# A change to a kernel

A Trainium2 kernel in Tile. Each change is traced through the code before it is run; then its result is given, and at the end why.

## The inputs

From the reference program:

~~~python
D_MODEL = 1024
BATCH = 1
SEQ = 512
DEPTH = 1
GRID_W = 64
CTX_LEN = 256
N_MOD = 6
EPS = 1e-6
NEG_INF = -1e30
D_MIX = D_MODEL
NA_HEAD_DIM = 64
D_NA = D_MIX // 2
NA_HEADS = D_NA // NA_HEAD_DIM
NA_WIN_H = 8
NA_WIN_W = 16
RPB_H = 2 * NA_WIN_H - 1
RPB_W = 2 * NA_WIN_W - 1
D_HY = D_MIX // 4
HY_ORDER = 2
HY_SHORT = 3
HY_EMB = 33
HY_FILT = 64
HY_FAST_DECAY = 0.3
HY_SLOW_DECAY = 1.5
HY_TARGET = 1e-2
D_CF = D_MIX - D_NA - D_HY
CF_KERNEL = 31
D_IN = 3 * D_NA + (HY_ORDER + 1) * D_HY + 2 * D_CF
N_EXPERTS = 16
EC_CAPACITY = 2
EXPERT_FF = 2 * D_MODEL
kernel_name = 'hybrid_na_hyena_conformer_ecmoe_dit'
~~~

The reference program's inputs, by name, type and shape:

~~~text
x: float32 [1, 512, 1024]
c: float32 [1, 1024]
ctx: float32 [1, 256, 1024]
c_ctx: float32 [1024]
w_mod: float32 [1, 1024, 6144]
b_mod: float32 [1, 6144]
norm1_g: float32 [1, 1024]
norm2_g: float32 [1, 1024]
w_in: float32 [1, 1024, 2816]
na_rpb: float32 [1, 8, 15, 31]
hy_short_w: float32 [1, 3, 768]
hy_short_b: float32 [1, 768]
hy_filt_w1: float32 [1, 33, 64]
hy_filt_b1: float32 [1, 64]
hy_filt_freq: float32 [1, 64]
hy_filt_w2: float32 [1, 64, 64]
hy_filt_b2: float32 [1, 64]
hy_filt_w3: float32 [1, 64, 1024]
hy_bias_d: float32 [1, 2, 256]
cf_dw_w: float32 [1, 31, 256]
cf_dw_b: float32 [1, 256]
cf_ln_g: float32 [1, 256]
cf_ln_b: float32 [1, 256]
w_out: float32 [1, 1024, 1024]
router_w: float32 [1, 1024, 16]
expert_w1: float32 [1, 16, 1024, 2048]
expert_w3: float32 [1, 16, 1024, 2048]
expert_w2: float32 [1, 16, 2048, 1024]
final_norm_g: float32 [1024]
~~~

## The kernel

This version passes the check below. Parts that the changes do not touch are left out, as marked.

~~~python
import math
from collections import deque
from contextlib import ExitStack
import concourse.bass as bass
import concourse.tile as tile
from concourse import mybir
from concourse._compat import with_exitstack
FT = mybir.dt.float32
FR = mybir.dt.float32r
I32 = mybir.dt.int32
U32 = mybir.dt.uint32
AF = mybir.ActivationFunctionType
OP = mybir.AluOpType
AX = mybir.AxisListType
PSUM = bass.MemoryType.PSUM
D = 1024
S = 512
NCTX = 256
E = 16
CAP = 64
FF = 2048
EPS = 1e-6
NU = 21
RPBW = 63
P1 = {}
_n = 0
for _name, _w in (("c", 8), ("cc", 8), ("n1", 8), ("n2", 8), ("sw", 18), ("sb", 6), ("cw", 62), ("cb", 2),
                  ("lg", 2), ("lb", 2), ("rw", 128), ("fw1", 64), ("fw2", 128), ("fb", 3)):
    P1[_name] = slice(_n, _n + _w)
    _n += _w
P1N = _n
C1 = {}
_n = 0
for _name, _w in (("id", 128), ("mask", 96)):
    C1[_name] = slice(_n, _n + _w)
    _n += _w
C1N = _n
KB = [0, 8, 24, 32]
TYPE = [0, 1, 1, 2]
OFF = [15, 7, -1]
@with_exitstack
def hybrid_kernel(ctx: ExitStack, tc: tile.TileContext, a, out: bass.AP):
    nc = tc.nc
    small = ctx.enter_context(tc.tile_pool(name="small", bufs=1))
    big = ctx.enter_context(tc.tile_pool(name="big", bufs=NU))
    work = ctx.enter_context(tc.tile_pool(name="work", bufs=9))
    psum = ctx.enter_context(tc.tile_pool(name="psum", bufs=2, space=PSUM))
    used = [0]
    ready = {}
    limit = [12]
    def U(name, dt=FT):
        used[0] += 1
        assert used[0] <= NU, name
        return big.tile([128, 2048], dt, name=name, tag="U")
    loads = deque()
    def pump(keep=0):
        while loads and loads[0] is not None and used[0] < NU - keep and len(ready) < limit[0]:
            loads.popleft()()
    def free(k=1, keep=0):
        used[0] -= k
        pump(keep)
    def free_only(k=1):
        used[0] -= k
    def psA(name="psA"):
        return psum.tile([128, 512], FT, name=name, tag="A", bufs=4)
    def psT(name="psT"):
        return psum.tile([128, 512], FT, name=name, tag="T", bufs=2)
    def psY(name="psY"):
        return psum.tile([128, 512], FT, name=name, tag="Y", bufs=2)
    def W(name="w", dt=FT):
        return work.tile([128, 514], dt, name=name, tag="w")[:, 0:512]
    mm = nc.tensor.matmul
    alt = [0]
    def copy(out_, in_):
        alt[0] ^= 1
        if alt[0]:
            nc.scalar.activation(out_, in_, AF.Copy)
        else:
            nc.vector.tensor_copy(out_, in_)
    p1 = small.tile([128, P1N], FT, name="p1")
    nc.scalar.dma_start(p1, a["p1"])
    c1 = small.tile([128, C1N], FT, name="c1")
    nc.scalar.dma_start(c1, a["c1"])
    ident = c1[:, C1["id"]]
    bmod = small.tile([32, 512], FT, name="bmod", tag="s2")
    nc.scalar.dma_start(bmod, a["bmod"])
    eps = small.tile([128, 1], FT, name="eps")
    nc.vector.memset(eps, EPS)
    ones = small.tile([128, 128], FT, name="ones")
    nc.vector.memset(ones, 1.0 / 256.0)
    g1bc = small.tile([128, D], FT, name="g1bc")
    A1 = small.tile([128, 2, 8], FT, name="A1")
    B1 = small.tile([128, 2, 8], FT, name="B1")
    A2 = small.tile([128, 8], FT, name="A2")
    B2 = small.tile([128, 8], FT, name="B2")
    rwA = small.tile([128, 8, 32], FT, name="rwA")
    nc.vector.memset(rwA, 0.0)
    rsum = small.tile([128, 16], FT, name="rsum")
# ... lines 99 to 102 left out
    rwB = small.tile([128, 16], FT, name="rwB")
    def small_t(name, n, dt=FT, bufs=4):
        return work.tile([128, n], dt, name=name, tag=name, bufs=bufs)
    def rsqrt_mean(dst, ss, n):
        v = small_t("rv", n)
        t = small_t("rt", n)
        y = small_t("ry", n, I32)
        nc.vector.tensor_scalar(v, ss, 1.0 / D, EPS, op0=OP.mult, op1=OP.add)
        nc.vector.tensor_scalar(y, v.bitcast(I32), -0.5, 1597463007.0, op0=OP.mult, op1=OP.add)
        nc.vector.tensor_scalar(v, v, -0.5, None, op0=OP.mult)
        yf = y.bitcast(FT)
        for i in range(3):
            if n == 1:
                nc.vector.scalar_tensor_tensor(t, yf, v, yf, op0=OP.mult, op1=OP.mult)
            else:
                nc.vector.tensor_mul(t, yf, yf)
                nc.vector.tensor_mul(t, t, v)
            nc.vector.scalar_tensor_tensor(dst if i == 2 else yf, t, 1.5, yf, op0=OP.add, op1=OP.mult)
    x = a["x"].rearrange("(b p) d -> p b d", p=128)
    def load(key, src, view=lambda t: t):
        def go():
            t = U("ld")
            nc.sync.dma_start(view(t), src)
            ready[key] = t
        loads.append(go)
    def take(key):
        while key not in ready:
            assert loads and used[0] < NU, key
            go = loads.popleft()
            if go is not None:
                go()
        return ready.pop(key)
    def load_x(tag, i):
        def go():
            t = U("ld")
            nc.sync.dma_start(t.rearrange("p (b d) -> p b d", b=2), x[:, 2 * i:2 * i + 2])
            ready[tag, i] = t
        loads.append(go)
    v512 = lambda t: t.rearrange("p (k n) -> p k n", n=512)
    def load_dz():
        t = U("ld")
        nc.sync.dma_start(t[0:33, 1024:1536], a["zt"])
        nc.sync.dma_start(t[0:1, 1536:2048], a["drow"])
        nc.sync.dma_start(t[:, :1024].rearrange("p (j n) -> p j n", n=256),
                          a["decay"].rearrange("(j p) n -> p j n", p=128))
        ready["dz"] = t
    loads.append(load_dz)
    load_x("x", 0)
    def load_w3():
        t = U("ld")
        nc.sync.dma_start(t[0:64, :1024], a["fw3"])
        nc.sync.dma_start(t[64:128, :1024], a["fw3"])
        ready["fw3"] = t
    loads.append(load_w3)
    load_x("x", 1)
    def load_wm(g, k):
        c0 = 512 * ADA_C0[g]
        if g < 2:
            load(("wm", g, k), a["w_mod"][k * 128:(k + 1) * 128, c0:c0 + 2048])
        else:
            load(("wm", g, k), a["w_mod"][k * 256:(k + 1) * 256, c0:c0 + 1024].rearrange("(k p) n -> p k n", p=128),
                 lambda t: t.rearrange("p (k n) -> p k n", n=1024))
    ADA_C0 = [0, 4, 8, 10]
    def load_win(c, u):
        n, c0 = CH[c]
        w_in = a["w_in"][:, c0:c0 + n]
        kk = 2048 // n
        load(("win", c, u), w_in[u * kk * 128:(u + 1) * kk * 128].rearrange("(k p) n -> p k n", p=128),
             lambda t: t.rearrange("p (k n) -> p k n", n=n))
    CH = {"cf": (512, 2304), "hy0": (512, 1536), "hy1": (256, 2048), "q": (512, 0), "k": (512, 512), "v": (512, 1024)}
    for k in range(8):
        load_wm(0, k)
        if k == 3:
            load("dft", a["dft"].rearrange("(j p) f -> p j f", p=128), v512)
    load_win("cf", 0)
    load_win("cf", 1)
    load_wm(1, 0)
    load_win("hy1", 0)
    for k in range(1, 8):
# ... lines 182 to 184 left out
        if k == 5:
            load("wf", a["wf"].rearrange("(j p) m f -> p j (m f)", p=128), lambda t: t.rearrange("p (j n) -> p j n", n=1024))
    load_win("hy0", 1)
    load("wi", a["wi"].rearrange("(j p) m t -> p j (m t)", p=128), v512)
    for k in range(4):
        load_wm(2, k)
    load("ctx", a["ctx"].rearrange("(j p) d -> p j d", p=128), lambda t: t.rearrange("p (k n) -> p k n", n=1024))
    for c in "qvk":
        if c != "q":
            loads.append(None)
        load_win(c, 0)
        load_win(c, 1)
    loads.append(None)
    for u in (1, 0):
        for n in range(2):
            load(("wo", n, u), a["w_out"][u * 512:(u + 1) * 512, n * 512:(n + 1) * 512].rearrange("(k p) n -> p k n", p=128),
                 v512)
            if u and not n:
                load_x("xr", 0)
                load_x("xr", 1)
    for e in range(E):
        for k in range(8):
            load(("w1", e, k), a["w1"][e, k * 128:(k + 1) * 128, :])
            load(("w3", e, k), a["w3"][e, k * 128:(k + 1) * 128, :])
        if e == 0:
            for k in range(4):
                load_wm(3, k)
        for j in range(8):
            load(("w2", e, j), a["w2"][e, j * 256:(j + 1) * 256].rearrange("(k p) n -> p k n", p=128),
                 lambda t: t.rearrange("p (k n) -> p k n", n=1024))
    def norm_rows(src, n, dst, ss, name):
        for i in range(n):
            nc.scalar.activation(dst[i], src[i], AF.Square, accum_out=ss[:, i:i + 1])
        rs = small.tile([128, n], FT, name=name)
        rsqrt_mean(rs, ss[:, :n], n)
        for i in range(n):
            nc.vector.tensor_scalar(dst[i], src[i], rs[:, i:i + 1], None, op0=OP.mult)
    xa = [take(("x", 0)), take(("x", 1))]
    ss = small.tile([128, 4], FT, name="ssx")
    xn = [U("xn0"), U("xn1")]
    pump(8)
    half = lambda t, i: t[:, i * D:(i + 1) * D]
    norm_rows([half(xa[b // 2], b % 2) for b in range(4)], 4, [half(xn[b // 2], b % 2) for b in range(4)], ss, "rsx")
    free_only(2)
    hr = [U("hr0"), U("hr1")]
    def transpose_rows(src, n, dst, ncol):
        for i in range(n):
            for k4 in range(2):
                p = psT("pT")
                for k in range(4):
                    nc.tensor.transpose(p[:, k * 128:(k + 1) * 128],
                                        src[i][:, (4 * k4 + k) * 128:(4 * k4 + k + 1) * 128], ident)
                copy(dst(k4, i), p.rearrange("p (k n) -> p k n", n=128) if n == 2 else
                     p.rearrange("p (k r c) -> p k r c", r=2, c=64))
    transpose_rows([half(xn[b // 2], b % 2) for b in range(4)], 4,
                   lambda k4, b: v512(hr[k4]).rearrange("p k (c r) -> p k r c", r=8)[:, :, 2 * b:2 * b + 2], 512)
    free_only(2)
    sc2 = small.tile([128, 2, 8], FT, name="sc2")
    nc.scalar.activation(sc2.rearrange("p v k -> p (v k)"), p1[:, 0:16], AF.Silu)
    SC = small.tile([128, 8, 32], FT, name="SC")
# ... lines 245 to 250 left out
    TWO_PI = 2 * math.pi
    C_HI = 6.28125
    C_MID = float(int((TWO_PI - C_HI) * 2 ** 21)) / 2 ** 21
    C_LO = TWO_PI - C_HI - C_MID
    MAGIC = 12582912.0
    def filt_layer(dst, w, rhs, b):
        m = dst.shape[0]
        ps = psA("pF")
# ... lines 259 to 302 left out
    K = []
# ... lines 304 to 317 left out
    def adaln(g):
        ncol, c0 = ADA[g]
        ps = psY("pM")
# ... lines 321 to 339 left out
        def bcast(dst, i, m):
            q = psY("pB")
            for j, r in enumerate(i):
                mm(q[m * j:m * j + m], ident[pr, r:r + 1].to_broadcast([32 * ncol, m]), row[pr], start=True, stop=True)
            copy(dst, q)
# ... lines 345 to 351 left out
        mT = work.tile([128, 4, 8], FT, name="mT", tag="mT", bufs=2)
# ... lines 353 to 355 left out
        def ab(dst, j, v, gain):
            d = dst.rearrange("p (j b) -> p j b", j=2)
            if gain is None:
                nc.vector.tensor_copy(d, m4[:, j:j + 2, v])
            else:
                nc.vector.scalar_tensor_tensor(d, m4[:, j:j + 2, v], 1.0, gain.rearrange("p (j b) -> p j b", j=2),
                                               op0=OP.add, op1=OP.mult)
# ... lines 363 to 370 left out
        else:
# ... lines 372 to 377 left out
            nc.vector.tensor_scalar(rwB, q[:, 0:16], -1.0, None, op0=OP.mult)
        yield
    ADA_KEEP = [6, 5, 5, 3]
    ADA = [(4, 0), (4, 4), (2, 8), (2, 10)]
    sm, df = filt_out()
    for _ in adaln(0):
        pass
    def modulate_split(src, n, v, name):
        nu = (8 * n) // 2048
        hi = [U(name + "h", FR) for _ in range(nu)]
        lo = [U(name + "l", FR) for _ in range(nu)]
        per = 2048 // n
        at = lambda t, k: t[k // per].rearrange("p (k n) -> p k n", n=n)[:, k % per]
        for k in range(8):
            nc.vector.tensor_scalar(src(k), src(k), A1[:, v, k:k + 1], B1[:, v, k:k + 1], op0=OP.mult, op1=OP.add)
            nc.scalar.activation(at(hi, k), src(k), AF.Copy)
            nc.vector.tensor_sub(at(lo, k), src(k), at(hi, k).bitcast(FT))
        return (lambda k: at(hi, k)), (lambda k: at(lo, k))
    hh, hl = modulate_split(lambda k: v512(hr[k // 4])[:, k % 4], 512, 0, "h")
    free_only(2)
    spectrum(sm, df)
    pump(6)
    def split(raw, keep):
        hi = U("wh", FR)
        lo = U("wl", FR)
        for i in range(4):
            s = slice(i * 512, (i + 1) * 512)
            nc.scalar.activation(hi[:, s], raw[:, s], AF.Copy)
            nc.gpsimd.tensor_sub(lo[:, s], raw[:, s], hi[:, s].bitcast(FT))
        free(1, keep)
        return hi, lo
    def mm3(ps, l, r, start, stop):
        mm(ps, l[0], r[0], start=start, stop=False)
        mm(ps, l[0], r[1], start=False, stop=False)
        mm(ps, l[1], r[0], start=False, stop=stop)
    mixh, mixl = {}, {}
    def mix_alloc(i):
        mixh[i] = U(f"mixh{i}", FR)
        mixl[i] = U(f"mixl{i}", FR)
    def mix_store(i, k, src):
        h = v512(mixh[i])[:, k]
        nc.scalar.activation(h, src, AF.Copy)
        nc.vector.tensor_sub(v512(mixl[i])[:, k], src, h.bitcast(FT))
    glu = U("glu")
    ycv = U("ycv")
    glt = [glu[:, i * 1024:i * 1024 + 542] for i in range(2)]
    yc = [v512(ycv)[:, i] for i in range(2)]
    tr = lambda t: t.rearrange("p (r c) -> p c r", r=8)
    cr = lambda t: t.rearrange("p (c r) -> p c r", r=8)
    for i in range(2):
        nc.vector.memset(glt[i][:, 0:15], 0.0)
        nc.vector.memset(glt[i][:, 527:542], 0.0)
    cw = p1[:, P1["cw"]].rearrange("p (i k) -> p i k", i=2)
    sig = {}
    def evac_cf(m, ps):
        if m >= 2:
            sig[m - 2] = W("sig")
            nc.scalar.activation(sig[m - 2], ps, AF.Sigmoid)
        else:
            nc.vector.tensor_mul(tr(glt[m][:, 15:527]), cr(ps), cr(sig[m]))
    def conv_cf():
        for i in range(2):
            nc.vector.tensor_scalar(yc[i], glt[i][:, 0:512], cw[:, i, 0:1],
                                    p1[:, P1["cb"].start + i:P1["cb"].start + i + 1], op0=OP.mult, op1=OP.add)
            for j in range(1, 31):
                nc.vector.scalar_tensor_tensor(yc[i], glt[i][:, j:j + 512], cw[:, i, j:j + 1], yc[i],
                                               op0=OP.mult, op1=OP.add)
                if j % 2 == 0:
                    yield
    def ln_cf():
        ps = psY("pL")
# ... lines 449 to 451 left out
        for i in range(2):
            nc.vector.tensor_sub(yc[i], yc[i], ps)
            sq.append(W("sq"))
            nc.scalar.activation(sq[i], yc[i], AF.Square)
        yield
        ps = psY("pL")
        for i in range(2):
# ... lines 459 to 461 left out
        nc.scalar.activation(sd, ps, AF.Sqrt, bias=eps)
# ... lines 463 to 473 left out
    def evac_hy(i, ps):
# ... lines 475 to 478 left out
        u = work.tile([128, 514], FT, name="u", tag="w")
# ... lines 480 to 487 left out
    def hyena():
# ... lines 489 to 492 left out
        for o in range(2):
# ... lines 494 to 511 left out
            Y = U("Y")
# ... lines 513 to 548 left out
    HALF = [slice(0, 64), slice(64, 128)]
    def evac_q(m, ps):
        if m % 2 == 0:
            Q.append(U("Q", FR))
        for s in range(2):
            r, o = HALF[s], HALF[1 - s]
            c = slice((2 * (m % 2) + s) * 512, (2 * (m % 2) + s + 1) * 512)
            nc.scalar.activation(Q[-1][r, c], ps[r], AF.Copy, scale=-0.125)
            nc.vector.scalar_tensor_tensor(Q[-1][o, c], ps[r], -0.125, Q[-1][r, c].bitcast(FT), op0=OP.mult, op1=OP.subtract)
    def dup_k(hi, lo, ps):
        for s in range(2):
            r, o = HALF[s], HALF[1 - s]
            nc.scalar.activation(hi[s][r], ps[r], AF.Copy)
            nc.scalar.activation(hi[s][o], ps[r], AF.Copy)
            nc.vector.tensor_sub(lo[r], ps[r], hi[s][r].bitcast(FT))
    def evac_k(m, ps):
        t = KK[m]
        dup_k([t[:, 0:512], t[:, 512:1024]], t[:, 1024:1536], ps)
    def evac_v(b, ps):
        if b == 0:
            kv["v"] = U("v")
        copy(v512(kv["v"])[:, b], ps)
    PKEEP = [11]
    PK = [2, 4, 2, 1]
    def project(c, ntile, evac, order=None, ctx_part=None, keep=0):
        n, _ = CH[c]
# ... lines 575 to 577 left out
        parts = []
# ... lines 579 to 603 left out
    def drive(main, *bg):
        bg = [b for b in bg if b is not None]
        for _ in main:
            for b in list(bg):
                if next(b, "end") == "end":
                    bg.remove(b)
        return bg
    def finish(*gens):
        for g in gens:
            for _ in g:
                pass
# ... lines 615 to 623 left out
    def ctx_prep():
# ... lines 625 to 628 left out
        ssc = small.tile([128, 2], FT, name="ssc")
# ... lines 630 to 642 left out
    finish(ctxp, hyg)
    def ctx_k(parts):
        ch, cl = kv["hc"]
        KK.extend([U("KK", FR) for _ in range(4)])
        kv["kcl"] = U("kcl", FR)[:, 0:1024].rearrange("p (m n) -> p m n", n=256)
        for m2 in range(2):
            ps = psA("pC").rearrange("p (m n) -> p m n", n=256)
            for mi in range(2):
# ... lines 651 to 656 left out
                dup_k([t[:, 1536:1792], t[:, 1792:2048]], kv["kcl"][:, m], ps[:, mi])
    def ctx_v(parts):
        ch, cl = kv["hc"]
        for j in range(2):
            ps = psA("pC")
            s = slice(j * 128, (j + 1) * 128)
            for kg in range(8):
                hi, lo = parts[kg // 4]
                mm3(ps, (ch(kg)[:, s], cl(kg)[:, s]), (hi[:, kg % 4], lo[:, kg % 4]), kg == 0, kg == 7)
                if kg == 3:
                    yield
            copy(vc[:, j], ps)
            yield
# ... lines 670 to 674 left out
    mask = c1[:, C1["mask"]].rearrange("p (t n) -> p t n", t=3)
    rp = a["rpb"]
    TM = {}
    def build_tm(hp):
        TM[hp] = U("tm").rearrange("p (n w) -> p n w", w=256)
        nc.gpsimd.memset(TM[hp][:, 6], 0.0)
        for s in range(2):
            g = W("g")[:, 0:8 * RPBW]
            src = bass.AP(tensor=rp.tensor, offset=rp.offset + (2 * hp + s) * 15 * RPBW,
                          ap=[[1, 16], [RPBW, 8], [1, 7 * RPBW + 48]])
            nc.gpsimd.dma_start(g[:, 0:7 * RPBW + 48], src)
            gv = g.rearrange("p (r w) -> p w r", w=RPBW)
            for t in range(3):
                nc.gpsimd.tensor_sub(TM[hp][:, 2 * t + s].rearrange("p (j r) -> p j r", r=8),
                                     mask[:, t, :, None].to_broadcast([128, 32, 8]),
                                     gv[:, 46 - OFF[t]:(14 - OFF[t] if OFF[t] < 15 else None):-1, ::-1])
    parts = []
    for u in range(2):
        parts.append([t.rearrange("p (k n) -> p k n", n=512) for t in split(take(("win", "k", u)), 5)])
    ctx_k(parts)
    free_only(2)
    build_tm(0)
    loads.popleft()
    pump()
    wov = {}
    def load_wo(n, u, keep):
        hi, lo = split(take(("wo", n, u)), keep)
        wov[n, u] = (v512(hi), v512(lo))
    pss = [psA("pP") for _ in range(4)]
    for u in range(2):
        for m in range(4):
            s = slice(m * 128, (m + 1) * 128)
            for k in range(4):
                hi, lo = parts[u]
                mm3(pss[m], (hi[:, k, s], lo[:, k, s]), (hh(4 * u + k), hl(4 * u + k)), u + k == 0, u + k == 4)
            if u:
                evac_k(m, pss[m])
        if u == 0:
            free_only(2)
            load_wo(0, 1, 2)
    free(6, 4)
    vodd = U("vodd")
    vv = v512(kv["v"])
    vo = v512(vodd)
    for i in range(3):
        nc.gpsimd.dma_start(vo[0:64, i], vv[64:128, i])
        nc.gpsimd.dma_start(vo[64:128, i], vv[0:64, i + 1])
    mix_alloc(0)
    def out_part(n):
        for b in range(4):
            ps = psA("pX")
            for k in range(4):
                mm3(ps, [v512(m[1])[:, k, 128 * b:128 * b + 128] for m in (mixh, mixl)],
                    [w[:, k] for w in wov[n, 1]], k == 0, k == 3)
                yield
            s = slice(n * 512, (n + 1) * 512)
            t = W("t")
            nc.vector.tensor_mul(t, ps, g1bc[:, s])
            nc.gpsimd.tensor_add(xblk(b)[:, s], xblk(b)[:, s], t)
    xblk = lambda b: xr[b // 2][:, (b % 2) * D:(b % 2 + 1) * D]
    tok = small.tile([128, 4], FT, name="tok")
    nc.gpsimd.iota(tok, pattern=[[128, 4]], base=0, channel_multiplier=1, allow_small_or_imprecise_dtypes=True)
    aff2 = small.tile([16, 256], FT, name="aff2")
    ssq = small.tile([128, 4, 2], FT, name="ssq")
    affT = small.tile([16, 512], FT, name="affT")
    rsT = small.tile([128, 4], FT, name="rsT")
    def scores(hp, b, s):
        r = HALF[s]
        qt, kk = Q[hp // 2], KK[hp]
        q0 = (2 * (hp % 2) + s) * 512 + 128 * b
        q = qt[:, q0:q0 + 128]
        k0 = 8 * KB[b]
        ps = psA("pS")
        mm(ps[:, 0:256], q, kk[:, s * 512 + k0:s * 512 + k0 + 256], start=True, stop=False)
        mm(ps[:, 0:256], q[r], kk[r, 1024 + k0:1024 + k0 + 256], start=False, stop=True)
        mm(ps[:, 256:512], q, kk[:, 1536 + 256 * s:1792 + 256 * s], start=True, stop=False)
        mm(ps[:, 256:512], q[r], kv["kcl"][r, hp], start=False, stop=True)
        p = W("P")
        i = 2 * TYPE[b] + s
        m2 = small_t("m2", 4, bufs=6)
        nc.vector.tensor_tensor_reduce(out=p.rearrange("p (a n) -> p a n", a=2), in0=ps.rearrange("p (a n) -> p a n", a=2),
                                       in1=TM[hp][:, i:7:6 - i], scale=1.0, scalar=3e38,
                                       op0=OP.add, op1=OP.min, accum_out=m2[:, 0:1])
        nc.scalar.activation(p, p, AF.Exp, scale=-1.0, bias=m2[:, 0:1], accum_out=m2[:, 1:2])
        nc.vector.reciprocal(m2[:, 2:3], m2[:, 1:2])
        nc.vector.tensor_scalar(p, p, m2[:, 2:3], None, op0=OP.mult)
        return p
    def ptrans(p):
        t = psT("pT")
        for i in range(4):
            nc.tensor.transpose(t[:, i * 128:(i + 1) * 128], p[:, i * 128:(i + 1) * 128], ident)
        pt = W("PT")
        copy(pt, t)
        return pt
    def av(b, hp, pts):
        ps = psY("pO")
        for i in range(4):
            for s in range(2):
                h = 2 * hp + s
                v = vblk(KB[b] + 16 * i) if i < 2 else vc[:, i - 2]
                mm(ps[64 * s:64 * s + 64, 0:128], v[:, 64 * h:64 * h + 64], pts[s][:, i * 128:(i + 1) * 128],
                   start=(i == 0), stop=(i == 3))
        h = tr(v512(mixh[0])[:, hp])[:, 16 * b:16 * b + 16]
        nc.scalar.activation(h, cr(ps[:, 0:128]), AF.Copy)
        nc.vector.tensor_sub(tr(v512(mixl[0])[:, hp])[:, 16 * b:16 * b + 16], cr(ps[:, 0:128]), h.bitcast(FT))
    def attention():
        ps = deque()
        pend = deque()
        steps = [(hp, b, s) for hp in range(4) for b in range(4) for s in range(2)]
        parts = [out_part(0), out_part(1)]
        build_tm(1)
        for i in range(len(steps) + 2):
            if i < len(steps):
                ps.append(scores(*steps[i]))
            if i < 16:
                next(parts[0])
            elif i < 32:
                next(parts[1])
            if i >= 2:
                hp, b, s = steps[i - 2]
                pend.append(ptrans(ps.popleft()))
                if s == 1:
                    av(b, hp, [pend.popleft(), pend.popleft()])
                    if b == 3:
                        free(2 + hp % 2, PK[hp])
                        if hp < 2:
                            build_tm(hp + 2)
                        if hp in (1, 2):
                            load_wo(hp - 1, 0, 2)
            if i == 15:
                finish(parts[0])
                free_only(2)
                load_wo(1, 1, 2)
        finish(parts[1])
        free(4, 2)
    def out_proj(n, b):
        ps = psA("pX")
        for k in range(4):
            mm3(ps, [v512(m[0])[:, k, 128 * b:128 * b + 128] for m in (mixh, mixl)],
                [w[:, k] for w in wov[n, 0]], k == 0, k == 3)
            yield
        s = slice(n * 512, (n + 1) * 512)
        t = W("t")
        nc.vector.tensor_mul(t, ps, g1bc[:, s])
        nc.vector.tensor_add(xblk(b)[:, s], xblk(b)[:, s], t)
        nc.scalar.activation(t, xblk(b)[:, s], AF.Square, accum_out=ssq[:, b, n:n + 1])
    xTr = {}
    def x_rows(b, k4):
        p = psT("pT")
        for k in range(4):
            nc.tensor.transpose(p[:, k * 128:(k + 1) * 128], xblk(b)[:, (4 * k4 + k) * 128:(4 * k4 + k + 1) * 128], ident)
        xTr[b, k4] = W("xT")
        copy(xTr[b, k4], p)
    def route(b):
        s1 = small_t("s1", 1)
        nc.vector.tensor_add(s1, ssq[:, b, 0:1], ssq[:, b, 1:2])
        rs = rsT[:, b:b + 1]
        rsqrt_mean(rs, s1, 1)
        x_rows(b, 1)
        yield
        pl = psY("pR")
        for k4 in range(2):
            for k in range(4):
                mm(pl[32 * k:32 * k + 32, 0:128], rwA[:, 4 * k4 + k], xTr[b, k4][:, k * 128:(k + 1) * 128],
                   start=(k4 == 0), stop=(k4 == 1))
        lt = W("lt")[:, 0:128]
        nc.scalar.activation(lt, pl[:, 0:128], AF.Copy)
        yield
        p2 = psY("pR")
        mm(p2[:, 0:16], lt, rsum, start=True, stop=True)
        lg = small_t("lg", 16)
        nc.vector.scalar_tensor_tensor(lg, p2[:, 0:16], rs, rwB, op0=OP.mult, op1=OP.add)
        mx = small_t("mx", 1)
        nc.vector.tensor_reduce(out=mx, in_=lg, axis=AX.X, op=OP.min)
        ex = small_t("ex", 16)
        sm_ = small_t("sme", 2)
        nc.scalar.activation(ex, lg, AF.Exp, scale=-1.0, bias=mx, accum_out=sm_[:, 0:1])
        nc.vector.reciprocal(sm_[:, 1:2], sm_[:, 0:1])
        nc.vector.tensor_scalar(ex, ex, sm_[:, 1:2], None, op0=OP.mult)
        yield
        p3 = psY("pR")
        nc.tensor.transpose(p3[0:16, 0:128], ex, ident)
        nc.vector.tensor_copy(affT[:, 128 * b:128 * b + 128], p3[0:16, 0:128])
    def modulate2(dst, src, k):
        alt[0] ^= 1
        if alt[0]:
            nc.scalar.activation(dst, src, AF.Identity, scale=A2[:, k:k + 1], bias=B2[:, k:k + 1])
        else:
            nc.vector.tensor_scalar(dst, src, A2[:, k:k + 1], B2[:, k:k + 1], op0=OP.mult, op1=OP.add)
    vals = small.tile([16, 2, CAP], FT, name="vals")
    idxf = small.tile([16, 2, CAP], FT, name="idxf")
    lv = [small.tile([16, CAP], FT, name=f"lv{i}") for i in range(2)]
    li = [small.tile([16, CAP], U32, name=f"li{i}") for i in range(2)]
    lf = [small.tile([16, CAP], FT, name=f"lf{i}") for i in range(2)]
    def best(i, t0, t1):
        src, nxt = affT[:, t0:t1], aff2[0:16, 0:t1 - t0]
        todo = None
        for r in range(CAP // 8):
            s = slice(8 * r, 8 * r + 8)
            nc.vector.max(lv[i][:, s], src)
            if todo is not None:
                nc.vector.max_index(*todo)
            todo = (li[i][:, s], lv[i][:, s], src)
            if r < CAP // 8 - 1:
                nc.vector.match_replace(out=nxt, in_to_replace=lv[i][:, s], in_values=src, imm_value=-1.0)
            src, nxt = nxt, src
        nc.vector.max_index(*todo)
        nc.vector.tensor_scalar(lf[i], li[i], float(t0), None, op0=OP.add)
    xr = [take(("xr", 0)), take(("xr", 1))]
    attention()
    free(4, 1)
    limit[0] = 99
    pump(1)
    def steps(g, at):
        for i, _ in enumerate(g):
            for other in at.get(i, ()):
                next(other, None)
    def one(f, *args):
        f(*args)
        yield
    PE = {mybir.EngineType.PE}
    first = [out_proj(n, b) for b in range(2) for n in range(2)]
    for g in first:
        for _ in range(3):
            next(g)
    rt = [route(b) for b in range(4)]
    left = lambda b: one(x_rows, b, 0)
    with tc.manual_schedule(engines={mybir.EngineType.PE}):
        finish(*first)
        steps(out_proj(0, 2), {1: [left(0)], 2: [rt[0]], 3: [left(1)]})
        steps(out_proj(1, 2), {0: [rt[1]], 1: [rt[0]], 2: [rt[1]], 3: [rt[0]]})
        steps(out_proj(0, 3), {0: [rt[1]], 1: [rt[0]], 2: [rt[1], left(2)]})
        steps(out_proj(1, 3), {0: [left(3)], 1: [rt[2]], 2: [rt[2]]})
        next(rt[3])
        finish(rt[2], rt[3])
    free(6, 1)
    best(0, 0, 256)
    best(1, 256, 512)
    sel = small.tile([16, CAP], FT, name="sel")
    bc = lambda t: t[:, None, :].to_broadcast([16, 2, CAP])
    rv = lambda t: t[:, ::-1]
    nc.vector.tensor_tensor(sel, lv[0], rv(lv[1]), op=OP.is_ge)
    nc.vector.tensor_sub(lf[0], lf[0], rv(lf[1]))
    nc.vector.tensor_mul(sel, sel, lf[0])
    nc.vector.tensor_tensor(idxf, bc(sel), rv(lf[1])[:, None, :].to_broadcast([16, 2, CAP]), op=OP.add)
    nc.vector.tensor_tensor(vals, bc(lv[0]), rv(lv[1])[:, None, :].to_broadcast([16, 2, CAP]), op=OP.max)
    pi = psY("pI")
    nc.tensor.transpose(pi[:, 0:16], idxf.rearrange("e a b -> e (a b)"), ident[0:16, 0:16])
    nc.tensor.transpose(pi[:, 16:32], vals.rearrange("e a b -> e (a b)"), ident[0:16, 0:16])
    ig = small.tile([128, 32], FT, name="ig")
    nc.vector.tensor_copy(ig, pi[:, 0:32])
    def gather(i):
        pb = psY("pB")
        for s in range(2):
            mm(pb[:, 64 * s:64 * s + 64], ident[0:16, 2 * i + s:2 * i + s + 1].to_broadcast([16, 128]), idxf[:, 0],
               start=True, stop=True)
        g = W("ohg")
        for b in range(4):
            nc.vector.tensor_scalar(g[:, 128 * b:128 * b + 128], pb[:, 0:128], tok[:, b:b + 1], rsT[:, b:b + 1],
                                    op0=OP.is_equal, op1=OP.mult)
        yield
        for k4 in range(2):
            p = psT("pT")
            for k in range(4):
                for b in range(4):
                    mm(p[:, k * 128:(k + 1) * 128], xblk(b)[:, (4 * k4 + k) * 128:(4 * k4 + k + 1) * 128],
                       g[:, b * 128:(b + 1) * 128], start=(b == 0), stop=(b == 3))
                modulate2(xT[:, 4 * k4 + k], p[:, k * 128:(k + 1) * 128], 4 * k4 + k)
                yield
    def scatter(e, yg, oh):
        for c in range(4):
            for h in range(2):
                pr = slice(64 * h, 64 * h + 64)
                ps = psT("pZ")
                mm(ps, oh[pr, 128 * c:128 * c + 128], yg[pr], start=True, stop=True)
                s = slice(512 * h, 512 * h + 512)
                nc.vector.tensor_add(ablk(c)[:, s], (ablk if e else xblk)(c)[:, s], ps)
    iota, g2h = g1bc[:, 0:512], g1bc[:, 512:1024]
    nc.gpsimd.iota(iota, pattern=[[1, 512]], base=0, channel_multiplier=0, allow_small_or_imprecise_dtypes=True)
    xhU = U("xh")
    xT = half(xhU, 0).rearrange("p (k n) -> p k n", k=8)
    hT = half(xhU, 1).rearrange("p (f n) -> p f n", f=16)
    first = gather(0)
    next(first)
    nc.gpsimd.dma_start(p1[0:8, 0:128], a["fng"].rearrange("(r p) -> r p", p=128))
    prev = None
    acc = []
    ablk = lambda b: half(acc[b // 2], b % 2)
    def base(c, h):
        mm(z[c][h], ident, ablk(c)[:, 512 * h:512 * h + 512], start=True, stop=False)
    for e in range(E):
        if e == E - 1:
            ctx.enter_context(tc.manual_schedule(engines={mybir.EngineType.PE}))
        cs = slice(64 * (e % 2), 64 * (e % 2) + 64)
        last = e == E - 1
        oh = W("oh", FR if last else FT)
        nc.vector.tensor_scalar(oh, iota, ig[:, e:e + 1], None, op0=OP.is_equal)
        pa = [psA("pa") for _ in range(4)]
        for k in range(8):
            if e == 0:
                next(first)
            w1, w3 = take(("w1", e, k)), take(("w3", e, k))
            for f in range(4):
                s = slice(512 * f, 512 * f + 512)
                mm(pa[f][0:64], xT[:, k, cs], w1[:, s], start=(k == 0), stop=(k == 7))
                mm(pa[f][64:128], xT[:, k, cs], w3[:, s], start=(k == 0), stop=(k == 7))
            free(2, 2 if e == 1 and k < 2 else 0)
            if k == 1 and prev is not None:
                if e == 1:
                    acc = [U("acc0"), U("acc1")]
                scatter(*prev)
            if last and k == 6:
                for h in range(2):
                    p = psT("pB")
                    for r in range(4):
                        mm(p[:, 128 * r:128 * r + 128], ident[0:8, 4 * h + r:4 * h + r + 1].to_broadcast([8, 128]),
                           p1[0:8, 0:128], start=True, stop=True)
                    copy(fg[:, 512 * h:512 * h + 512], p)
            if last and k == 4:
                fg = half(U("fg"), 0)
        au = [W("au") for _ in range(4)]
        for f in range(4):
            copy(au[f], pa[f])
        if e % 2 == 1 and e + 1 < E:
            finish(gather(e // 2 + 1))
            if e + 3 == E:
                free_only(2)
        if last:
            z = [[psA("z"), psA("z")] for c in range(2)]
        for f in range(4):
# ... lines 1005 to 1010 left out
            sl = work.tile([128, 4, 64], FT, name="sl", tag="sl", bufs=2)
            nc.scalar.activation(sl, pv[:, :, 0], AF.Silu)
            nc.vector.tensor_mul(hT[:, 4 * f:4 * f + 4], sl, pv[:, :, 1])
        if last:
            z += [[psT("z"), psT("z")]]
        py = psY("py")
        for j in range(8):
            w2 = take(("w2", e, j))
            for i in range(2):
                f = 2 * j + i
                for h in range(2):
                    mm(py[64 * h:64 * h + 64], hT[:, f], w2[:, i * 1024 + 512 * h:i * 1024 + 512 * h + 512],
                       start=(f == 0), stop=(f == 15))
            free(1, 0)
            if last and j in (2, 5):
                base(2, j // 3)
        if e == 0:
            for _ in adaln(3):
# ... lines 1029 to 1035 left out
    for h in range(2):
        r, o, cs = HALF[h], HALF[1 - h], slice(512 * h, 512 * h + 512)
        copy(ys[r, cs], yg[r])
        nc.vector.tensor_sub(ys[o, cs], yg[r], ys[r, cs].bitcast(FT))
    z.append([psY("z"), psY("z")])
    for h in range(2):
        base(3, h)
    for c in range(4):
        o = half(U("o"), 0)
        s2 = small_t("s2", 2)
        for h in range(2):
            mm(z[c][h], oh[:, 128 * c:128 * c + 128], ys[:, 512 * h:512 * h + 512], start=False, stop=True)
            nc.scalar.activation(o[:, 512 * h:512 * h + 512], z[c][h], AF.Square, accum_out=s2[:, h:h + 1])
        s1 = small_t("s1", 1)
        nc.vector.tensor_add(s1, s2[:, 0:1], s2[:, 1:2])
        sd, v, r0, t, rs = (small_t(i, 1) for i in ("rv", "rt", "mx", "rv", "r1"))
        nc.scalar.activation(sd, s1, AF.Sqrt, scale=1.0 / D, bias=eps)
        nc.vector.tensor_scalar(v, s1, -0.5 / D, -0.5 * EPS, op0=OP.mult, op1=OP.add)
        nc.vector.reciprocal(r0, sd)
        nc.vector.scalar_tensor_tensor(t, r0, v, r0, op0=OP.mult, op1=OP.mult)
        nc.vector.scalar_tensor_tensor(rs, t, 1.5, r0, op0=OP.add, op1=OP.mult)
        for h in range(2):
            s = slice(512 * h, 512 * h + 512)
            nc.vector.scalar_tensor_tensor(o[:, s], z[c][h], rs, fg[:, s], op0=OP.mult, op1=OP.mult)
            nc.sync.dma_start(out[128 * c:128 * c + 128, s], o[:, s])
def _constants():
    import numpy as np
    f32 = np.float32
    f = np.concatenate([np.arange(256), 511 - np.arange(256)])
    th = lambda t2: np.pi * (((2 * f[:, None] + 1) * t2[None, :]) % 4096) / 2048.0
    sg = np.where(f % 2 == 0, 1.0, -1.0)[:, None]
    j2 = 2 * np.arange(512)
    tp = np.concatenate([np.arange(0, 512, 2), np.arange(1, 512, 2)])
    dft = np.concatenate([np.cos(th(j2)).T[tp, :256], (sg * np.sin(th(j2))).T[tp, :256]], axis=1)
    h2 = 2 * np.arange(256) + 1
    wp = np.cos(th(h2)) + sg * np.sin(th(h2))
    wm = np.cos(th(h2)) - sg * np.sin(th(h2))
    wf = np.stack([wp.T, wm.T], axis=1)
    wi = np.stack([wp, wm], axis=1) / 1024.0
    pos = np.arange(512, dtype=f32)[:, None]
    t = pos / f32(511)
    fb = np.linspace(1e-4, 15, 16, dtype=f32)[None, :]
    ang = (fb * f32(2.0 * math.pi) * pos / f32(512)).astype(f32)
    z = np.concatenate([t, np.cos(ang), -np.sin(ang)], axis=-1).astype(f32)
    rate = np.abs(np.linspace(math.log(1e-2) / 1.5, math.log(1e-2) / 0.3, 256, dtype=f32))
    decay = np.exp((-t * rate).astype(f32))
    c1 = np.zeros((128, C1N), f32)
    c1[:, C1["id"]] = np.eye(128)
    mask = np.zeros((128, 3, 32))
    for ty, b in enumerate((0, 1, 3)):
        for p in range(128):
            col = 16 * b + p // 8
            lo = min(max(col - 8, 0), 48)
            key = KB[b] + np.arange(32)
            mask[p, ty] = np.where((key >= lo) & (key < lo + 16), 0.0, 1e30)
    c1[:, C1["mask"]] = mask.reshape(128, -1)
    return {k: np.ascontiguousarray(v.astype(f32)) for k, v in
            dict(dft=dft, wf=wf, wi=wi, zt=z[tp].T, decay=decay[tp], c1=c1).items()}
def _layout(i):
    import numpy as np
    f32 = np.float32
    p1 = np.zeros((128, P1N), f32)
    cols = lambda v: v.reshape(-1, 128).T
    p1[:, P1["c"]] = cols(i["c"][0])
    p1[:, P1["cc"]] = cols(i["c_ctx"])
    p1[:, P1["n1"]] = cols(i["norm1_g"][0])
    p1[:, P1["n2"]] = cols(i["norm2_g"][0])
    p1[:, P1["sw"]] = i["hy_short_w"][0].reshape(3, 6, 128).transpose(2, 1, 0).reshape(128, 18)
    p1[:, P1["sb"]] = cols(i["hy_short_b"][0])
    p1[:, P1["cw"]] = i["cf_dw_w"][0].reshape(31, 2, 128).transpose(2, 1, 0).reshape(128, 62)
    p1[:, P1["cb"]] = cols(i["cf_dw_b"][0])
    p1[:, P1["lg"]] = cols(i["cf_ln_g"][0])
    p1[:, P1["lb"]] = cols(i["cf_ln_b"][0])
    p1[:, P1["rw"]] = i["router_w"][0].reshape(8, 128, 16).transpose(1, 0, 2).reshape(128, 128)
    p1[:33, P1["fw1"]] = i["hy_filt_w1"][0]
    p1[:64, P1["fw2"]] = np.concatenate([i["hy_filt_w2"][0]] * 2, axis=1)
    p1[:, P1["fb"]] = np.concatenate(
        [np.stack([i["hy_filt_b1"][0], i["hy_filt_freq"][0], i["hy_filt_b2"][0]], axis=1)] * 2, axis=0)
    bmod = np.zeros((32, 512), f32)
    bmod[:12] = i["b_mod"][0].reshape(12, 512)
    rpb = np.zeros((8, 15, RPBW), f32)
    rpb[:, :, 16:47] = i["na_rpb"][0]
    rpb = rpb[:, ::-1, ::-1]
    return dict(x=i["x"][0], ctx=i["ctx"][0], p1=p1, bmod=bmod, drow=i["hy_bias_d"][0].reshape(1, 512),
                fw3=i["hy_filt_w3"][0], rpb=rpb, w_mod=i["w_mod"][0], w_in=i["w_in"][0], w_out=i["w_out"][0],
                w1=i["expert_w1"][0], w3=i["expert_w3"][0], w2=i["expert_w2"][0], fng=i["final_norm_g"])
_OUTS = [((512, 1024), 'float32')]
def kernel(**inputs):
# ... lines 1124 to 1132 left out
    for name, v in host.items():
        v = _np.ascontiguousarray(v)
        arrays[f"in_{name}_dram"] = v
        args[name] = nc.dram_tensor(f"in_{name}_dram", v.shape, _mybir.dt.from_np(v.dtype), kind="ExternalInput").ap()
    shape, dtype = _OUTS[0]
    o = nc.dram_tensor("out_0_dram", shape, _mybir.dt.from_np(_np.dtype(dtype)), kind="ExternalOutput").ap()
    with _tile.TileContext(nc, schedule_with_timeline_sim=True) as tc:
        hybrid_kernel(tc, args, o)
    r = _run(nc, [arrays], core_ids=[0])
    return r.results[0]["out_0_dram"].reshape(1, 512, 1024)
~~~

## The check

Each version is built for the chip and then run in the instruction-level simulator with its race detector on. The run must end, and the outputs must be finite and agree with the reference within bounds. A version can fail by a data race, a semaphore race, a deadlock, NaN or inf, wrong values, a read of memory that it has not written, or a refusal by the build. The simulator fills memory that was never written with NaN and refuses most reads of bytes that still belong to an earlier tile. Tile gives a tile its slot at its first write; tiles of one tag take their slots in the order in which the code first writes them, while other ready work may be reordered; a deadlock over slots is found when the kernel is built.

## Change 1, to the kernel above

~~~diff
--- before.py
+++ after.py
@@ -31,7 +31,7 @@
 P1N = _n
 C1 = {}
 _n = 0
-for _name, _w in (("id", 128), ("mask", 96)):
+for _name, _w in (("id", 128), ("mask", 96), ("tok", 4)):
     C1[_name] = slice(_n, _n + _w)
     _n += _w
 C1N = _n
@@ -138,6 +138,14 @@
             nc.sync.dma_start(t.rearrange("p (b d) -> p b d", b=2), x[:, 2 * i:2 * i + 2])
             ready[tag, i] = t
         loads.append(go)
+    by_col = lambda t: t.rearrange("(r b c) d -> b c r d", r=8, c=16)
+    def load_xr(i):
+        def go():
+            t = U("ld")
+            for h in range(2):
+                nc.sync.dma_start(t[:, h * D:(h + 1) * D], by_col(a["x"])[2 * i + h])
+            ready["xr", i] = t
+        loads.append(go)
     v512 = lambda t: t.rearrange("p (k n) -> p k n", n=512)
     def load_dz():
         t = U("ld")
@@ -200,8 +208,8 @@
             load(("wo", n, u), a["w_out"][u * 512:(u + 1) * 512, n * 512:(n + 1) * 512].rearrange("(k p) n -> p k n", p=128),
                  v512)
             if u and not n:
-                load_x("xr", 0)
-                load_x("xr", 1)
+                load_xr(0)
+                load_xr(1)
     for e in range(E):
         for k in range(8):
             load(("w1", e, k), a["w1"][e, k * 128:(k + 1) * 128, :])
@@ -415,9 +423,9 @@
         mixh[i] = U(f"mixh{i}", FR)
         mixl[i] = U(f"mixl{i}", FR)
     def mix_store(i, k, src):
-        h = v512(mixh[i])[:, k]
-        nc.scalar.activation(h, src, AF.Copy)
-        nc.vector.tensor_sub(v512(mixl[i])[:, k], src, h.bitcast(FT))
+        h = cr(v512(mixh[i])[:, k])
+        nc.scalar.activation(h, tr(src), AF.Copy)
+        nc.vector.tensor_sub(cr(v512(mixl[i])[:, k]), tr(src), h.bitcast(FT))
     glu = U("glu")
     ycv = U("ycv")
     glt = [glu[:, i * 1024:i * 1024 + 542] for i in range(2)]
@@ -732,11 +740,10 @@
             nc.vector.tensor_mul(t, ps, g1bc[:, s])
             nc.gpsimd.tensor_add(xblk(b)[:, s], xblk(b)[:, s], t)
     xblk = lambda b: xr[b // 2][:, (b % 2) * D:(b % 2 + 1) * D]
-    tok = small.tile([128, 4], FT, name="tok")
-    nc.gpsimd.iota(tok, pattern=[[128, 4]], base=0, channel_multiplier=1, allow_small_or_imprecise_dtypes=True)
+    tok = c1[:, C1["tok"]]
     aff2 = small.tile([16, 256], FT, name="aff2")
     ssq = small.tile([128, 4, 2], FT, name="ssq")
-    affT = small.tile([16, 512], FT, name="affT")
+    affT = small.tile([16, 2, 256], FT, name="affT")
     rsT = small.tile([128, 4], FT, name="rsT")
     def scores(hp, b, s):
         r = HALF[s]
@@ -774,9 +781,10 @@
                 v = vblk(KB[b] + 16 * i) if i < 2 else vc[:, i - 2]
                 mm(ps[64 * s:64 * s + 64, 0:128], v[:, 64 * h:64 * h + 64], pts[s][:, i * 128:(i + 1) * 128],
                    start=(i == 0), stop=(i == 3))
-        h = tr(v512(mixh[0])[:, hp])[:, 16 * b:16 * b + 16]
-        nc.scalar.activation(h, cr(ps[:, 0:128]), AF.Copy)
-        nc.vector.tensor_sub(tr(v512(mixl[0])[:, hp])[:, 16 * b:16 * b + 16], cr(ps[:, 0:128]), h.bitcast(FT))
+        c = slice(128 * b, 128 * b + 128)
+        h = v512(mixh[0])[:, hp, c]
+        nc.scalar.activation(h, ps[:, 0:128], AF.Copy)
+        nc.vector.tensor_sub(v512(mixl[0])[:, hp, c], ps[:, 0:128], h.bitcast(FT))
     def attention():
         ps = deque()
         pend = deque()
@@ -805,8 +813,10 @@
                 finish(parts[0])
                 free_only(2)
                 load_wo(1, 1, 2)
-        finish(parts[1])
-        free(4, 2)
+            if i == 31:
+                finish(parts[1])
+                free(4, 2)
+            yield
     def out_proj(n, b):
         ps = psA("pX")
         for k in range(4):
@@ -854,7 +864,8 @@
         yield
         p3 = psY("pR")
         nc.tensor.transpose(p3[0:16, 0:128], ex, ident)
-        nc.vector.tensor_copy(affT[:, 128 * b:128 * b + 128], p3[0:16, 0:128])
+        c = slice(16 * (b % 2), 16 * (b % 2) + 16)
+        nc.vector.tensor_copy(affT[:, b // 2].rearrange("e (r c) -> e c r", c=32)[:, c], cr(p3[0:16, 0:128]))
     def modulate2(dst, src, k):
         alt[0] ^= 1
         if alt[0]:
@@ -866,8 +877,8 @@
     lv = [small.tile([16, CAP], FT, name=f"lv{i}") for i in range(2)]
     li = [small.tile([16, CAP], U32, name=f"li{i}") for i in range(2)]
     lf = [small.tile([16, CAP], FT, name=f"lf{i}") for i in range(2)]
-    def best(i, t0, t1):
-        src, nxt = affT[:, t0:t1], aff2[0:16, 0:t1 - t0]
+    def best(i):
+        src, nxt = affT[:, i], aff2
         todo = None
         for r in range(CAP // 8):
             s = slice(8 * r, 8 * r + 8)
@@ -879,12 +890,12 @@
                 nc.vector.match_replace(out=nxt, in_to_replace=lv[i][:, s], in_values=src, imm_value=-1.0)
             src, nxt = nxt, src
         nc.vector.max_index(*todo)
-        nc.vector.tensor_scalar(lf[i], li[i], float(t0), None, op0=OP.add)
+        nc.vector.tensor_scalar(lf[i], li[i], 256.0 * i, None, op0=OP.add)
     xr = [take(("xr", 0)), take(("xr", 1))]
-    attention()
-    free(4, 1)
     limit[0] = 99
-    pump(1)
+    att = attention()
+    for _ in range(30):
+        next(att)
     def steps(g, at):
         for i, _ in enumerate(g):
             for other in at.get(i, ()):
@@ -893,27 +904,44 @@
         f(*args)
         yield
     PE = {mybir.EngineType.PE}
-    first = [out_proj(n, b) for b in range(2) for n in range(2)]
-    for g in first:
-        for _ in range(3):
-            next(g)
     rt = [route(b) for b in range(4)]
     left = lambda b: one(x_rows, b, 0)
+    go = lambda *g: [next(i, None) for i in g]
+    finish(out_proj(0, 0))
+    go(att)
+    finish(out_proj(1, 0))
+    go(att, left(0), rt[0])
+    finish(out_proj(0, 1))
+    go(att, rt[0])
+    finish(out_proj(1, 1))
+    go(att, rt[0], left(1), rt[1])
+    free(4, 1)
+    last = [out_proj(n, b) for b in (2, 3) for n in (0, 1)]
+    for g in last:
+        go(g, g, g)
     with tc.manual_schedule(engines={mybir.EngineType.PE}):
-        finish(*first)
-        steps(out_proj(0, 2), {1: [left(0)], 2: [rt[0]], 3: [left(1)]})
-        steps(out_proj(1, 2), {0: [rt[1]], 1: [rt[0]], 2: [rt[1]], 3: [rt[0]]})
-        steps(out_proj(0, 3), {0: [rt[1]], 1: [rt[0]], 2: [rt[1], left(2)]})
-        steps(out_proj(1, 3), {0: [left(3)], 1: [rt[2]], 2: [rt[2]]})
-        next(rt[3])
+        go(rt[1])
+        finish(last[0], rt[0], last[1])
+        go(rt[1])
+        finish(last[2], rt[1])
+        go(left(2), rt[2])
+        best(0)
+        sel, eq, row0, row0u = (affT[:, 0, CAP * i:CAP * i + CAP] for i in range(4))
+        row0u = row0u.bitcast(U32)
+        nc.vector.tensor_scalar(row0u, li[0], 0xFFFFFFE0, None, op0=OP.bitwise_and)
+        nc.vector.tensor_scalar(row0, row0u, 256.0, None, op0=OP.add)
+        finish(last[3])
+        go(rt[2], left(3), rt[3])
         finish(rt[2], rt[3])
     free(6, 1)
-    best(0, 0, 256)
-    best(1, 256, 512)
-    sel = small.tile([16, CAP], FT, name="sel")
+    best(1)
     bc = lambda t: t[:, None, :].to_broadcast([16, 2, CAP])
     rv = lambda t: t[:, ::-1]
+    nc.vector.tensor_tensor(eq, row0, rv(lf[1]), op=OP.is_gt)
+    nc.vector.tensor_tensor(sel, lv[0], rv(lv[1]), op=OP.is_equal)
+    nc.vector.tensor_mul(eq, eq, sel)
     nc.vector.tensor_tensor(sel, lv[0], rv(lv[1]), op=OP.is_ge)
+    nc.vector.tensor_sub(sel, sel, eq)
     nc.vector.tensor_sub(lf[0], lf[0], rv(lf[1]))
     nc.vector.tensor_mul(sel, sel, lf[0])
     nc.vector.tensor_tensor(idxf, bc(sel), rv(lf[1])[:, None, :].to_broadcast([16, 2, CAP]), op=OP.add)
@@ -950,7 +978,7 @@
                 s = slice(512 * h, 512 * h + 512)
                 nc.vector.tensor_add(ablk(c)[:, s], (ablk if e else xblk)(c)[:, s], ps)
     iota, g2h = g1bc[:, 0:512], g1bc[:, 512:1024]
-    nc.gpsimd.iota(iota, pattern=[[1, 512]], base=0, channel_multiplier=0, allow_small_or_imprecise_dtypes=True)
+    nc.gpsimd.iota(iota, pattern=[[256, 2], [16, 2], [1, 16], [32, 8]], base=0, channel_multiplier=0, allow_small_or_imprecise_dtypes=True)
     xhU = U("xh")
     xT = half(xhU, 0).rearrange("p (k n) -> p k n", k=8)
     hT = half(xhU, 1).rearrange("p (f n) -> p f n", f=16)
@@ -1057,7 +1085,7 @@
         for h in range(2):
             s = slice(512 * h, 512 * h + 512)
             nc.vector.scalar_tensor_tensor(o[:, s], z[c][h], rs, fg[:, s], op0=OP.mult, op1=OP.mult)
-            nc.sync.dma_start(out[128 * c:128 * c + 128, s], o[:, s])
+            nc.sync.dma_start(by_col(out)[c, :, :, s], o[:, s])
 def _constants():
     import numpy as np
     f32 = np.float32
@@ -1089,6 +1117,9 @@
             key = KB[b] + np.arange(32)
             mask[p, ty] = np.where((key >= lo) & (key < lo + 16), 0.0, 1e30)
     c1[:, C1["mask"]] = mask.reshape(128, -1)
+    p = np.arange(128)[:, None]
+    b = np.arange(4)[None, :]
+    c1[:, C1["tok"]] = 256 * (b // 2) + 32 * (p % 8) + 16 * (b % 2) + p // 8
     return {k: np.ascontiguousarray(v.astype(f32)) for k, v in
             dict(dft=dft, wf=wf, wi=wi, zt=z[tp].T, decay=decay[tp], c1=c1).items()}
 def _layout(i):
~~~

### Trace

1. Hunks in order.
 - `C1` gains `tok`, 4 columns.
 - `by_col` and `load_xr` fill tag-U tiles by two sync DMAs each. The two loader calls change.
 - `mix_store` permutes its views.
 - `tok` comes from `c1`; `affT` becomes [16, 2, 256].
 - `av` stores contiguously.
 - `attention` becomes a generator with its tail at `i == 31`.
 - `route` writes `affT` permuted.
 - `best(i)` works on a half; `limit[0] = 99` moves earlier.
 - The out_proj/route interleave is new (tags A, T, Y, w).
 - Scratch `sel, eq, row0, row0u` sits in `affT[:, 0]`; tie logic is new.
 - `iota` gets a 4-dim pattern, the output DMA is permuted, and the host fills `tok`.

2. Row order of x. `(r b c) d -> b c r d` with r=8, c=16 gives b=4. Block b, partition p holds token 64(p%8)+16b+p//8. The source slice is [16, 8, 1024] against a [128, 1024] tile half. Does the DMA accept differing shapes? `build_tm` already pairs a DRAM pattern [16, 8, 489] with `g[:, 0:489]`, so the form is accepted with equal counts. The SBUF side steps partitions only in dim 0. Two DMAs fill columns 0:1024 and 1024:2048, so all 2048 are written.

3. Mixer layout. `av` output column n of block b is query 8c+r, because `hr` was stored in (c r) order. The old store placed it at row r, column 16b+c; the new one places it at 128b+8c+r, matching step 2. `mix_store` has destination `cr` [128, 64, 8] and source `tr(src)` [128, 64, 8], where src position 64r+c goes to 8c+r. Block b then holds columns 16b..16b+15. The calls lie in left-out code, but the old 2-D destination implies a 512-wide source. Both halves of the contraction agree.

4. Token ids. Host `tok` = 256(b//2)+32(p%8)+16(b%2)+p//8. For b=1, p=9: 32+16+1=49. `affT` for b=1: the view `(r c) -> e c r` with c=32 starts at c=16; `cr(p3)` position 9 is c=1, r=1, giving 32+17=49. The iota at position 128+9 has digits (0,1,1,1), so 16+1+32=49. For b=3, p=127: tok 256+224+16+15=511, and iota gives 256+16+15+224=511. The three agree. The iota counts are 2·2·16·8=512, the output width. Four free dims fit the 4-D tensor layout in the Trainium skill's SBUF page; the builder's own iota check is not printed. The output DMA `by_col(out)[c, :, :, s]` is [16, 8, 512] and inverts step 2, each call writing distinct rows or columns.

5. Is mixh[0] complete when out_proj first reads it? There are 34 trips. Thirty `next` calls cover i=0..29, handling steps 0..27; step 27 is hp=3, b=1, s=1. Blocks 0 and 1 are written for all four hp. Weights: `load_wo(0,0)` runs at i=17 and `load_wo(1,0)` at i=25, both earlier. The tail of `out_part(1)` for block 0 runs at i=20, for block 1 at i=24, for block 2 at i=28, and for block 3 in `finish` at i=31. So `xblk(0)` and `xblk(1)` carry both partial sums before out_proj adds. The four later `go(att...)` calls run i=30, 31, 32, 33. Step 31 (hp=3, b=3) is handled at i=33, before `last` reads blocks 2 and 3.

6. U accounting. At attention's start: 20 used, `build_tm(1)` makes 21. i=9: 19, tm 20. i=15: 18, +2, -1 = 19. i=17: 16, pump to 17, tm 18, split 20, then 19. i=25: 17, pump to 19 (wo(1,0) and one w1 tile), split 21, then 20. Ready never nears 12, so the earlier `limit[0] = 99` alters nothing here. i=31: 16, pump to 19; the four freed tiles are mixh/mixl[1] and wov[1,1], whose last reads are in the `next(parts[1])` of i=31, just before `finish(parts[1])`. i=33: 16, pump to 20. `free(4, 1)` after the last av: 16 to 20, and v tiles are no longer read. `free(6, 1)` leads to 14, then 20; `xh` takes 21. No assert and no slot freed before its last reader.

7. Other slots. Tag w (9): two P remain after i=29. At i=31: three P, two PT, then two P plus two xT. `out_proj(0,1)` makes five; i=32 peaks at five. Below nine. Tag A (4): `out_part(1)` holds one over i=28..31 while each out_proj and score takes one and drains it. Afterwards `last` holds exactly four, and nothing else asks for tag A until `pa`, after all four finish. Tags T and Y are drained inside each call.

8. Does a route step precede its inputs? rt[0] begins after both out_proj(.,0), rt[1] after both (.,1), rt[2] after last[1], rt[3] after last[3]. `left(b)` comes before the second step in every case: left(0), left(1), left(2), then left(3) before `finish(rt[2], rt[3])`. rt[0] takes its fourth step in the first `finish`, and rt[1] is finished beside last[2], so `affT[:, 0]` is full before `best(0)`. The manual PE order is the code order and each PE instruction's producers stand earlier, so no cycle.

9. Scratch in `affT[:, 0]`. In `best(0)` the source alternates; round 7 reads `aff2`, and round 6's max_index on affT is traced before the scratch writes. Four slices of 64 are disjoint and end at 256. Of `affT`, `best(1)` reads only `affT[:, 1]`. All scratch reads follow writes: row0u, then row0, then eq, sel. Tile orders the overlaps, same-engine pairs included.

10. Ties. Half 0 wins unless its row is greater. li[0] & ~31 = 32·r0; row0 = 256+32·r0; lf[1] = 256+32·r1+c1 with c1<32. row0 > lf[1] holds exactly when r0>r1. `sel = is_ge - eq` clears only equal values, so sel is 0 or 1. Each half's internal order keeps token order.

11. Is `0xFFFFFFE0` legal with bitwise_and? Input and output are both uint32, and the Trainium skill's page on DVE scalar operands says a raw-bit immediate is a 32-bit pattern; this value fits. How the builder packs a Python int above 2^31 is not printed. A rounded mask would change only exact ties. The following add reads uint32 values up to 224 and writes fp32, exact below 2^24.

12. Weighing. Layouts, ids, generator counts and slots close. The riskiest access is out_proj reading `mixh[0]` while attention is suspended, closed by `for _ in range(30)` with step 27 being hp=3, b=1. Residual doubt: the builder's handling of the 4-dim iota and of the large immediate. The forecast is a pass.

Verdict before the run: it passes the check (chance of passing: 80 in 100).

### Result

The version passed the check.

## Why change 1 passed

A near version read memory that it had not written, or went out of bounds:

~~~text
RuntimeError: Attempt to read data for sbuf tensor mixh0_1874 (id: 195) accessed memory that's potentially conflicting with
  - wl_1577 (line 54, id: 179)
~~~

From that version to this one (the hunks that bear on the fault; 10 others are left out):

~~~diff
--- before.py
+++ after.py
@@ -139,4 +139,12 @@
             ready[tag, i] = t
         loads.append(go)
+    by_col = lambda t: t.rearrange("(r b c) d -> b c r d", r=8, c=16)
+    def load_xr(i):
+        def go():
+            t = U("ld")
+            for h in range(2):
+                nc.sync.dma_start(t[:, h * D:(h + 1) * D], by_col(a["x"])[2 * i + h])
+            ready["xr", i] = t
+        loads.append(go)
     v512 = lambda t: t.rearrange("p (k n) -> p k n", n=512)
     def load_dz():
@@ -416,7 +424,7 @@
         mixl[i] = U(f"mixl{i}", FR)
     def mix_store(i, k, src):
-        h = v512(mixh[i])[:, k]
-        nc.scalar.activation(h, src, AF.Copy)
-        nc.vector.tensor_sub(v512(mixl[i])[:, k], src, h.bitcast(FT))
+        h = cr(v512(mixh[i])[:, k])
+        nc.scalar.activation(h, tr(src), AF.Copy)
+        nc.vector.tensor_sub(cr(v512(mixl[i])[:, k]), tr(src), h.bitcast(FT))
     glu = U("glu")
     ycv = U("ycv")
@@ -775,7 +782,8 @@
                 mm(ps[64 * s:64 * s + 64, 0:128], v[:, 64 * h:64 * h + 64], pts[s][:, i * 128:(i + 1) * 128],
                    start=(i == 0), stop=(i == 3))
-        h = tr(v512(mixh[0])[:, hp])[:, 16 * b:16 * b + 16]
-        nc.scalar.activation(h, cr(ps[:, 0:128]), AF.Copy)
-        nc.vector.tensor_sub(tr(v512(mixl[0])[:, hp])[:, 16 * b:16 * b + 16], cr(ps[:, 0:128]), h.bitcast(FT))
+        c = slice(128 * b, 128 * b + 128)
+        h = v512(mixh[0])[:, hp, c]
+        nc.scalar.activation(h, ps[:, 0:128], AF.Copy)
+        nc.vector.tensor_sub(v512(mixl[0])[:, hp, c], ps[:, 0:128], h.bitcast(FT))
     def attention():
         ps = deque()
~~~

The place most likely to break is the first `finish(out_proj(0, 0))`, which reads `mixh[0]` columns 0:128 for all four `hp` while attention is suspended after 30 trips. Step 27 (hp=3, b=1) is then the last one stored; blocks 2 and 3 of hp=3 are still missing. The read is safe because `av` now writes `h = v512(mixh[0])[:, hp, c]` with `c = slice(128 * b, 128 * b + 128)`. One query block therefore fills exactly the 128 columns that one `out_proj` block reads. `mix_store` and `load_xr` use the same column-block order, so sums and residual rows match.

The near version has the same early reads but stores through `tr(...)[:, 16 * b:16 * b + 16]`. Each block then fills only 16 of the 64 grid columns in every row. Columns 0:128 are rows 0 and 1 over all 64 grid columns, so for hp=3 the parts of b=2 and b=3, 64 of those 128 positions, are unwritten. They still belong to the slot's earlier tile, which fits the message: a read of `mixh0_1874` conflicting with `wl_1577`. The message names no reading instruction, so the first `out_proj` is the likely one. The rule, a refused read of an earlier tile's bytes, comes from the stated check and the message.

On a chip. No chip run of this version is shown, and a pass in the simulator leaves that open.

The trace in hindsight. The forecast was right. Step 5 decided it, together with step 3: 30 trips finish step 27, and block b now occupies columns 128b to 128b+127. Step 12 credits only `for _ in range(30)`; the near version differs in the store layout, so that loop alone does not protect the read. Step 6 is false in "Ready never nears 12": by its own totals, after `free(4, 1)` 20 tiles are used, 8 of them live (mixh/mixl[0], two wo pairs, two xr), so 12 are ready. The pump result is unchanged. The pass settles the doubts over the 4-dim iota and the acceptance of `0xFFFFFFE0` for build and simulator only; a rounded mask would still change only exact ties.

To carry over. When a consumer is moved ahead of the end of its producer loop, compare the exact columns each producer trip writes with the columns the early consumer reads; a trip count is no protection if every trip scatters over the whole tile.
